# A change to a kernel

A Trainium2 kernel in Tile. Each change is traced through the code before it is run; then its result is given, and at the end why.

## The inputs

From the reference program:

~~~python
D_MODEL = 1024
BATCH = 1
SEQ = 512
DEPTH = 4
GRID_W = 64
CTX_LEN = 256
N_MIXERS = 3
HEAD_DIM = 64
WA_HEADS = D_MODEL // HEAD_DIM
WA_KV_HEADS = WA_HEADS // 4
WA_GROUP = WA_HEADS // WA_KV_HEADS
WINDOW = 128
BLOCK = 128
DA_HEADS = D_MODEL // (2 * HEAD_DIM)
D_FF = 128 * ((8 * D_MODEL // 3 + 127) // 128)
CONV_W = 3
ROPE_BASE = 10000.0
EPS = 1e-6
F32 = jnp.float32
kernel_name = "hybrid_interleaved_dit_trunk"
_drawn_inputs = setup_inputs
def setup_inputs(seed: int = 0) -> dict:
    key = jax.random.key(seed)
    ks = iter(jax.random.split(key, 256))
    def nrm(shape, scale):
        return jax.random.normal(next(ks), shape, F32) * scale
    def gain(n):
        return 1.0 + nrm((n,), 0.02)
    D = D_MODEL
    p = {}
    p["x"] = nrm((BATCH, SEQ, D), 1.0)
    p["c"] = nrm((BATCH, D), 1.0)
    p["ctx"] = nrm((BATCH, CTX_LEN, D), 1.0)
    p["c_ctx"] = nrm((D,), 1.0)
    for i in range(DEPTH):
        kind = i % N_MIXERS
        pre = "l%d_" % i
        p[pre + "ada_w"] = nrm((D, 6 * D), 0.5 * D ** -0.5)
        p[pre + "ada_b"] = nrm((6 * D,), 0.02)
        p[pre + "norm1"] = gain(D)
        p[pre + "norm2"] = gain(D)
        if kind == 0:
            p[pre + "sc_in"] = nrm((D, 3 * D), D ** -0.5)
            p[pre + "sc_conv"] = nrm((CONV_W, D), CONV_W ** -0.5)
            p[pre + "sc_out"] = nrm((D, D), D ** -0.5)
        elif kind == 1:
            p[pre + "wa_qkv"] = nrm((D, (WA_HEADS + 2 * WA_KV_HEADS) * HEAD_DIM), D ** -0.5)
            p[pre + "wa_qnorm"] = gain(HEAD_DIM)
            p[pre + "wa_knorm"] = gain(HEAD_DIM)
            p[pre + "wa_sink"] = nrm((WA_HEADS,), 0.5)
            p[pre + "wa_out"] = nrm((WA_HEADS * HEAD_DIM, D), (WA_HEADS * HEAD_DIM) ** -0.5)
        else:
            p[pre + "da_qkv"] = nrm((D, 3 * D), D ** -0.5)
            p[pre + "da_qnorm"] = gain(HEAD_DIM)
            p[pre + "da_knorm"] = gain(HEAD_DIM)
            p[pre + "da_lq1"] = nrm((HEAD_DIM,), 0.1)
            p[pre + "da_lk1"] = nrm((HEAD_DIM,), 0.1)
            p[pre + "da_lq2"] = nrm((HEAD_DIM,), 0.1)
            p[pre + "da_lk2"] = nrm((HEAD_DIM,), 0.1)
            p[pre + "da_subln"] = gain(2 * HEAD_DIM)
            p[pre + "da_out"] = nrm((D, D), D ** -0.5)
        p[pre + "ffn_up"] = nrm((D, 2 * D_FF), D ** -0.5)
        p[pre + "ffn_conv_w"] = nrm((CONV_W, D_FF), CONV_W ** -0.5)
        p[pre + "ffn_conv_b"] = nrm((D_FF,), 0.02)
        p[pre + "ffn_down"] = nrm((D_FF, D), D_FF ** -0.5)
    return p
def setup_inputs(seed=0):
    import zlib
    import numpy as np
    out = dict(_drawn_inputs(seed))
    spreads = {}
    factors = {'l0_norm1': 3.896,
     'l0_norm2': 8.0,
     'l0_ffn_conv_b': 8.0,
     'l1_ada_b': 2.936,
     'l1_norm1': 8.0,
     'l1_norm2': 8.0,
     'l1_wa_qnorm': 8.0,
     'l1_wa_knorm': 8.0,
     'l1_wa_sink': 8.0,
     'l1_ffn_conv_b': 24.05,
     'l2_norm1': 30.78,
     'l2_norm2': 22.522,
     'l2_da_qnorm': 39.249,
     'l2_da_knorm': 45.543,
     'l2_da_lq1': 16.773,
     'l2_da_lk1': 3.392,
     'l2_da_lq2': 64.0,
     'l2_da_lk2': 5.394,
     'l2_da_subln': 64.0,
     'l2_ffn_conv_b': 32.589,
     'l3_norm1': 5.43,
     'l3_norm2': 64.0,
     'l3_ffn_conv_b': 64.0}
    for name, (base, spread) in spreads.items():
        noise = np.random.default_rng([zlib.crc32(name.encode()), seed]).standard_normal(out[name].shape)
        drawn = base * np.exp(spread * noise) if base else spread * noise
        out[name] = jnp.asarray(drawn.astype(out[name].dtype))
    for name, factor in factors.items():
        out[name] = (out[name] * factor).astype(out[name].dtype)
    return out
~~~

## The kernel

This version passes the check below. Parts that the changes do not touch are left out, as marked.

~~~python
import math
from contextlib import ExitStack
import concourse.bass as bass
import concourse.tile as tile
from concourse import mybir
from concourse.masks import make_identity
F32 = mybir.dt.float32
F32R = mybir.dt.float32r
AF = mybir.ActivationFunctionType
ALU = mybir.AluOpType
AX = mybir.AxisListType
PSUM = bass.MemoryType.PSUM
P = 128
D = 1024
KC = D // P
SEQ = 512
CTX = 256
TOK = SEQ + CTX
D_FF = 2816
NF = D_FF // P
DEPTH = 4
HD = 64
EPS = 1e-6
LAM_INIT = 0.8 - 0.6 * math.exp(-0.3 * 2)
LAT = (0, SEQ, 0)
H0, H1 = (0, SEQ // 2, 0), (0, SEQ // 2, SEQ // 2)
CTXS = (1, CTX, 0)
REGIONS = (CTXS, LAT)
OFF = {0: 0, 1: SEQ}
def parts_of(regions):
    return [q for r in regions for q in ((H0, H1) if r is LAT else (r,))]
GRP = 2
class Trunk:
    def __init__(self, tc, A, out, stop=None):
        self.tc, self.nc, self.A, self.out, self.stop = tc, tc.nc, A, out, stop
        self.xside = "left"
    def plan_weights(self):
        A = self.A
        w = []
        def pairs(n, up, down):
            for kind, c in self.pair_order(n):
                w.extend(up(c) if kind == "up" else [down[c]])
        for l in range(DEPTH):
            if l % 3 == 0:
                win = A[f"l{l}_sc_in"]
                pairs(KC, lambda c: [win[part * KC + c] for part in (1, 2, 0)], A[f"l{l}_sc_out"])
            elif l == 1:
                for grp in (2, 0, 1):
                    for kp in range(KC // 2):
                        w.append(A["l1_wa_qkv"][grp, kp])
                for c in range(KC):
                    w.append(A["l1_wa_out"][c])
            else:
                for grp in (2, 3, 0, 1, 4, 5):
                    for kp in range(KC // 2):
                        w.append(A["l2_da_qkv"][grp, kp])
                for c in range(KC):
                    w.append(A["l2_da_out"][c])
            wup = A[f"l{l}_ffn_up"]
            pairs(NF, lambda f: [wup[NF + f], wup[f]], A[f"l{l}_ffn_down"])
        self.wplan = w
        self.wlimit = len(w)
        self.wpos = 0
        self.wready = []
        self.wraw = []
        self.LA = 4
        self.LR = 7
        self.filler = []
        self.lo_pool = False
    def _fetch(self):
        i = len(self.wraw)
        raw = self.wpool.tile([P, D], F32, name=f"wr{i}", tag="wr", bufs=self.WR)
        self.nc.sync.dma_start(raw, self.wplan[i])
        self.wraw.append(raw)
    def _split(self):
        i = len(self.wready)
        raw = self.wraw[i]
        hi = self.wpool.tile([P, D], F32R, name=f"wh{i}", tag="wh", bufs=self.WS)
        lo = self.wpool.tile([P, D], F32R, name=f"wl{i}", tag="wl", bufs=self.WS)
        self.nc.scalar.copy(hi, raw)
        (self.nc.gpsimd if self.lo_pool else self.nc.vector).tensor_tensor(lo, raw, hi.bitcast(F32), ALU.subtract)
        self.wready.append((hi, lo))
        self.wraw[i] = None
    def prefetch(self, n):
        self.wlimit = len(self.wplan)
        for _ in range(n):
            self._split()
            yield
    def get_w(self, src):
        i = self.wpos
        while len(self.wraw) < min(len(self.wplan), i + self.LR):
            self._fetch()
        while len(self.wready) < min(self.wlimit, i + self.LA + 1):
            self._split()
        assert self.wplan[i] is src or repr(self.wplan[i]) == repr(src)
        self.wpos += 1
        r = self.wready[i]
        self.wready[i] = None
        return r
    def ps(self, name):
        return self.pp.tile([P, 1024], F32, name=name, tag="ps", bufs=2)
    def pb(self, name):
        return self.pp.tile([P, 512], F32, name=name, tag="pb", bufs=4)
    def pt(self, name):
        return self.pp.tile([P, 512], F32, name=name, tag="pb", bufs=4)
    def small(self, n, name):
        return self.cp.tile([P, n], F32, name=name, tag=f"sm{n}", bufs=8)
    def ntmp(self, name, dt=F32):
        return self.cp.tile([P, SEQ], dt, name=name, tag="nt", bufs=4)
    def mm3(self, ps, wh, wl, xh, xl, first, last):
        mm = self.nc.tensor.matmul
        mm(ps, wh, xh, start=first, stop=False)
        mm(ps, wh, xl, start=False, stop=False)
        mm(ps, wl, xh, start=False, stop=last)
    def tr(self, out, x):
        self.nc.tensor.transpose(out.bitcast(F32R), x, self.identr)
    def rstd(self, v, src, n, width):
        nc = self.nc
        nc.vector.tensor_scalar(v, src, 1.0 / width, EPS, ALU.mult, ALU.add)
        r = self.small(n, "rstd")
        nc.gpsimd.tensor_tensor(r, v, self.mhalf[:, :n], ALU.pow)
        return r
    def bcast_cols(self, ps, r, n):
        for t in range(n):
            self.nc.tensor.matmul(ps[:, t * P:(t + 1) * P], r[:, t:t + 1].to_broadcast([P, P]), self.ident,
                                  start=True, stop=True)
    def setup(self, es):
        tc, nc, A = self.tc, self.nc, self.A
        self.cp = cp = es.enter_context(tc.tile_pool(name="const", bufs=1))
        self.pp = es.enter_context(tc.tile_pool(name="psum", bufs=1, space=PSUM))
        self.WR, self.WS = 3, 5
        self.wpool = es.enter_context(tc.tile_pool(name="w", bufs=1))
        pk = cp.tile([P, self.A["pack"].shape[1]], F32, name="pack")
        nc.sync.dma_start(pk, self.A["pack"])
        pos = 0
        def take(*dims):
            nonlocal pos
            n = math.prod(dims)
            v = pk[:, pos:pos + n]
            pos += n
            if len(dims) == 2:
                return v.rearrange("p (a b) -> p a b", b=dims[1])
            return v
        craw = take(KC, 2)
        self.cpair = cp.tile([P, KC, 2], F32, name="csilu")
        nc.scalar.activation(self.cpair, craw, AF.Silu)
        self.ident = cp.tile([P, P], F32, name="ident")
        make_identity(nc, self.ident)
        self.identr = cp.tile([P, P], F32R, name="identr")
        nc.vector.tensor_copy(self.identr, self.ident)
        self.ones = cp.tile([P, P], F32, name="ones")
        nc.gpsimd.memset(self.ones, 1.0)
        self.mhalf = cp.tile([P, 8], F32, name="mhalf")
        nc.gpsimd.memset(self.mhalf, -0.5)
        self.ada_b = [take(6, KC) for _ in range(DEPTH)]
        self.g1 = [take(KC) for _ in range(DEPTH)]
# ... lines 157 to 163 left out
        for l in range(DEPTH):
            for s in ((0, 1) if l < 3 else (0,)):
                self.mods[l, s] = cp.tile([P, 6, KC], F32, name=f"mod{l}_{s}")
        hL = [cp.tile([P, SEQ], F32, name=f"hL{k}") for k in range(KC)]
        self.hC2 = [cp.tile([P, 2, CTX], F32, name=f"hC{k}") for k in range(KC // 2)]
        hC = [self.hC2[k // 2][:, k % 2, :] for k in range(KC)]
        self.h = {0: hL, 1: hC}
    def load_h(self):
        for k in range(KC):
            self.nc.sync.dma_start(self.h[1][k], self.A["ctx"][k])
        for k in range(KC):
            self.nc.sync.dma_start(self.h[0][k], self.A["x"][k])
    def ada_vecs(self, l, m):
        return (0, 1) if l < 2 or (l == 2 and m < 2) else (0,)
    def ada_first(self, m):
        nc = self.nc
        acc = self.ps(f"adaf{m}")
        for k in range(KC):
            raw = self.wpool.tile([P, D], F32, name=f"adaf{m}_{k}", tag="wr", bufs=self.WR)
            nc.sync.dma_start(raw, self.A["l0_ada_w"][k, m])
            for j in (0, 512):
                nc.tensor.matmul(acc[0:2, j:j + 512], self.cpair[:, k, :], raw[:, j:j + 512], start=k == 0, stop=k == KC - 1)
        yield
        row = self.adap.tile([2, D], F32, name=f"adar{m}", tag="acc0", bufs=2)
# ... lines 188 to 195 left out
    def ada_mod(self, l, m):
        nc = self.nc
        vecs = self.ada_vecs(l, m)
        acc = {v: self.adap.tile([P, D], F32, name=f"acc{l}_{m}_{v}", tag=f"acc{v}", bufs=2 - v) for v in vecs}
        raws = []
        def load(k):
            raw = self.adap.tile([P, D], F32, name=f"adaw{l}_{m}_{k}", tag="ar", bufs=2)
            keep(nc.sync.dma_start(raw, self.A[f"l{l}_ada_w"][k, m]))
            raws.append(raw)
        keep = self.tc.keep_in_program_order
        load(0)
        for k in range(KC):
            if k + 1 < KC:
                load(k + 1)
            yield
            raw = raws.pop(0)
            for v in vecs:
                c = self.cpair[:, k, v:v + 1]
                if k == 0:
                    keep(nc.scalar.activation(acc[v], raw, AF.Copy, scale=c))
                else:
                    keep(nc.vector.scalar_tensor_tensor(acc[v], raw, c, acc[v], ALU.mult, ALU.add))
        for v in reversed(vecs):
            nc.gpsimd.partition_all_reduce(acc[v], acc[v], P, bass.bass_isa.ReduceOp.add)
            i = (l * 6 + m) * 2 + v
            nc.gpsimd.dma_start(self.arow[i:i + 1, :], acc[v][0:1, :])
            col = self.small(KC, "acol")
            nc.gpsimd.dma_start(col, self.arow[i].rearrange("(k p) -> p k", p=P))
            nc.vector.tensor_tensor(self.mods[l, v][:, m, :], col, self.ada_b[l][:, m, :], ALU.add)
        for _ in vecs:
            yield
    def ada_run(self, which):
        for l, m in which:
            yield from self.ada_mod(l, m)
    def tick(self, n):
        for _ in range(n):
            if next(self.ada, "end") == "end":
                break
    def norm_steps(self, l, s, second):
# ... lines 235 to 244 left out
        for k in range(KC):
            if k == 0:
                nc.scalar.activation(acc, h[0], AF.Square)
            else:
                sq = self.ntmp("nsq")[:, :T]
                nc.scalar.activation(sq, h[k], AF.Square)
                nc.gpsimd.tensor_tensor(acc, acc, sq, ALU.add)
            yield
        yield
# ... lines 254 to 267 left out
        for k in range(KC):
            t1 = self.cp.tile([P, T], F32, name="nt1", tag="n1", bufs=3)
            nc.vector.scalar_tensor_tensor(t1, h[k], gsc[:, k:k + 1], rb, ALU.mult, ALU.mult)
            hi = xp.tile([P, T], F32R, name=f"xh{sid}_{off}_{k}", tag=f"xh{sid}", bufs=KC * (2 - sid))
            lo = xp.tile([P, T], F32R, name=f"xl{sid}_{off}_{k}", tag=f"xl{sid}", bufs=KC * (2 - sid))
            sh = mod[:, base, k:k + 1]
            nc.scalar.activation(hi, t1, AF.Identity, bias=sh)
            nc.vector.scalar_tensor_tensor(lo, t1, sh, hi.bitcast(F32), ALU.add, ALU.subtract)
            xs.append((hi, lo))
            if k % 2:
                yield
    def project(self, src, xn, parts, name, acc=None):
        (wh, wl), ps = acc or (self.get_w(src), self.ps(name))
        for s in parts:
            sid, T, off = s
            o = ps[:, OFF[sid] + off:OFF[sid] + off + T]
            for k in range(KC):
                xh, xl = xn[s][k]
                w = slice(k * P, (k + 1) * P)
                self.mm3(o, wh[:, w], wl[:, w], xh, xl, k == 0, k == KC - 1)
        return (wh, wl), ps
    def project_two(self, srcs, xn, regions, names, first):
        parts = parts_of(regions)
        if first:
            accs = [self.project(src, xn, parts[:-1], n) for src, n in zip(srcs, names)]
            for src, n, acc in zip(srcs, names, accs):
                yield self.project(src, xn, parts[-1:], n, acc)[1]
        else:
            for src, n in zip(srcs, names):
                yield self.project(src, xn, parts, n)[1]
    def down_steps(self, units, ws, gate, parts, pools):
        nc = self.nc
        n = 0
        for part in parts:
            for oc in range(KC):
                for sid, T, off in part:
                    ps = pools[n % len(pools)]("pd")[:, :T]
                    n += 1
                    for i, u in enumerate(units):
                        xh, xl = [v[:, off:off + T] for v in u[sid]] if (sid, T, off) not in u else u[sid, T, off]
                        w = slice(oc * P, (oc + 1) * P)
                        self.mm3(ps, ws[i][0][:, w], ws[i][1][:, w], xh, xl, i == 0, i == len(ws) - 1)
                    hk = self.h[sid][oc][:, off:off + T]
                    nc.vector.scalar_tensor_tensor(hk, ps, gate[sid][:, oc:oc + 1], hk, ALU.mult, ALU.add)
                    yield
    def begin(self, s):
        if self.next is None or s not in parts_of(self.next[1]):
            return iter(())
        if self.xn_next is None:
            self.close_x()
            self.open_x()
            self.xn_next = {}
        return self.norm_steps(self.next[0], s, self.next[2])
    def boundary(self, seq, gate, before=()):
        prev = list(before)
        for s, units, ws, last in seq:
            nrm = self.begin(s) if last else iter(())
            for _ in self.down_steps(units, ws, gate, [[s]], (self.pt, self.pb)):
                next(nrm, None)
                for g in prev:
                    next(g, None)
            if last:
                for g in prev:
                    for _ in g:
                        pass
                prev = []
            prev.append(nrm)
        for g in prev:
            for _ in g:
                pass
    def timeline(self, tasks, rate):
        live = []
        tasks = sorted(tasks, key=lambda t: t[0])
        at, due, end = 0, 0.0, max(t[1] for t in tasks)
        while at < end:
            while tasks and tasks[0][0] <= at:
                live.append([tasks.pop(0), 0])
            for e in live:
                (b0, b1, n, g), done = e
                want = (at + 1 - b0) * n // (b1 - b0)
                if at + 1 >= b1:
                    for _ in g:
                        pass
                else:
                    for _ in range(want - done):
                        next(g, None)
                    e[1] = want
            live = [e for e in live if at + 1 < e[0][1]]
            due += rate
            self.fill(int(due))
            due -= int(due)
            at += 1
    def fill(self, n):
        while n and self.filler:
            if next(self.filler[0], self) is self:
                self.filler.pop(0)
            else:
                n -= 1
    def pads(self, y, streams):
        self.gp = []
        for i in range(2):
            g = y.tile([P, TOK + 4], F32, name=f"gp{i}")
            for col in (0, SEQ + 1, TOK + 2):
                self.nc.gpsimd.memset(g[:, col:col + 1], 0.0)
            self.gp.append(g)
    def taps(self, y, gp, w, b, n):
        nc = self.nc
        t = y.tile([P, TOK + 2], F32, name="cv", tag="cv", bufs=3)[:, :n]
        if b is None:
            nc.vector.tensor_scalar(t, gp[:, 1:1 + n], w[:, 1:2], 1.0, ALU.mult, ALU.mult)
        else:
            nc.vector.tensor_scalar(t, gp[:, 1:1 + n], w[:, 1:2], b, ALU.mult, ALU.add)
        nc.vector.scalar_tensor_tensor(t, gp[:, 0:n], w[:, 0:1], t, ALU.mult, ALU.add)
        nc.vector.scalar_tensor_tensor(t, gp[:, 2:2 + n], w[:, 2:3], t, ALU.mult, ALU.add)
        return t
    def unit(self, y, t, ps, streams):
        nc = self.nc
        W = sum(T for _, T, _ in streams)
        m = y.tile([P, TOK], F32, name="fm", tag="fm", bufs=2)
        for sid, T, _ in streams:
            o = OFF[sid]
            to = o + sid
            nc.vector.tensor_tensor(m[:, o:o + T], t[:, to:to + T], ps[:, o:o + T], ALU.mult)
        hi = y.tile([P, TOK], F32R, name="mh", tag="mh", bufs=2 * GRP)
        lo = y.tile([P, TOK], F32R, name="ml", tag="ml", bufs=2 * GRP)
        nc.scalar.copy(hi[:, :W], m[:, :W])
        nc.vector.tensor_tensor(lo[:, :W], m[:, :W], hi[:, :W].bitcast(F32), ALU.subtract)
        return {sid: (hi[:, OFF[sid]:OFF[sid] + T], lo[:, OFF[sid]:OFF[sid] + T]) for sid, T, _ in streams}
    def span(self, streams):
        return TOK + 1 if len(streams) == 2 else SEQ
    @staticmethod
    def pair_order(n):
        order = []
        for g in range(0, n - 2, GRP):
            order += [("up", c) for c in range(g, g + GRP)]
            if g:
                order += [("down", c) for c in range(g - GRP, g)]
        return order + [("up", n - 2), ("up", n - 1)] + [("down", c) for c in range(n - 4, n)]
    def pairs(self, n, up, rows, gate, streams, ticks):
        us = {}
        ws = []
        for kind, c in self.pair_order(n):
            if kind == "up":
                us[c] = up(c)
                if c < n - GRP:
                    self.tick(ticks)
                continue
            ws.append(self.get_w(rows[c]))
            if c < n - 4 and len(ws) == GRP:
                for _ in self.down_steps([us.pop(c - 1), us.pop(c)], ws, gate, [list(streams)], (self.pt, self.pb)):
                    pass
                ws = []
        us = [us[c] for c in range(n - 4, n)]
        first, *rest = parts_of(streams)
        seq = [(first, us[:2], ws[:2], False), (first, us[2:], ws[2:], True)]
        self.boundary(seq + [(s, us, ws, True) for s in rest], gate)
    def ffn(self, l, xn, streams, y, ticks=0):
        nc, A = self.nc, self.A
        n = self.span(streams)
        def up(f):
            gp = self.gp[f % 2]
            two = self.project_two([A[f"l{l}_ffn_up"][c] for c in (NF + f, f)], xn, streams, ("pg", "pa"), f == 0)
            pg = next(two)
            for sid, T, _ in streams:
                o = OFF[sid]
                nc.scalar.copy(gp[:, o + sid + 1:o + sid + 1 + T], pg[:, o:o + T])
            t = self.taps(y, gp, self.fcw[l][:, f, :], self.fcb[l][:, f:f + 1], n)
            nc.scalar.activation(t, t, AF.Silu)
            pa = next(two)
            return self.unit(y, t, pa, streams)
        gate = {sid: self.mods[l, sid][:, 5, :] for sid, _, _ in streams}
        self.pairs(NF, up, A[f"l{l}_ffn_down"], gate, streams, ticks)
    def conv_mixer(self, l, xn, streams, y, ticks=0):
        nc, A = self.nc, self.A
        n = self.span(streams)
        W = sum(T for _, T, _ in streams)
        win = A[f"l{l}_sc_in"]
        def up(c):
            gp = self.gp[c % 2]
            two = self.project_two([win[KC + c], win[2 * KC + c]], xn, streams, ("pc", "ph"), c == 0)
            pc = next(two)
            cs = y.tile([P, TOK], F32, name="cs", tag="fm", bufs=2)
            nc.scalar.copy(cs[:, :W], pc[:, :W])
            ph = next(two)
            for sid, T, _ in streams:
                o = OFF[sid]
                nc.vector.tensor_tensor(gp[:, o + sid + 1:o + sid + 1 + T], cs[:, o:o + T], ph[:, o:o + T], ALU.mult)
            t = self.taps(y, gp, self.scw[l][:, c, :], None, n)
            pb = self.project(win[c], xn, parts_of(streams), "pb")[1]
            return self.unit(y, t, pb, streams)
        gate = {sid: self.mods[l, sid][:, 2, :] for sid, _, _ in streams}
        self.pairs(KC, up, A[f"l{l}_sc_out"], gate, streams, ticks)
    def rope_tables(self, l, kind, yt):
        nc, A = self.nc, self.A
        cosf = yt.tile([P, SEQ // P, HD], F32, name=f"cos{l}", tag="pt", bufs=self.PT)
        nc.sync.dma_start(cosf, A["cos"])
        sinf = yt.tile([P, SEQ // P, HD], F32, name=f"sin{l}", tag="pt", bufs=self.PT)
        nc.sync.dma_start(sinf, A["sin"])
        gains = yt.tile([P, 2, 2, HD], F32, name=f"gain{l}")
        nc.sync.dma_start(gains, A[f"l{l}_gain"])
        tabs = {}
        for which, sc in (("q", HD ** -0.5), ("k", 1.0)):
# ... lines 470 to 472 left out
            gc = yt.tile([P, SEQ // P, HD], F32, name=f"gc{l}{which}")
            gs = yt.tile([P, SEQ // P, HD], F32, name=f"gs{l}{which}")
# ... lines 475 to 479 left out
    def qk_post(self, ps, n, tab, tt, out, y):
# ... lines 481 to 495 left out
        u = y.tile([P, 512], F32, name="pu", tag="pt", bufs=self.PT)[:, :n * HD]
        nc.vector.tensor_tensor(u.rearrange("p (h d) -> p h d", d=HD), t0.rearrange("p (h d) -> p h d", d=HD),
                                gc[:, tt, None, :].to_broadcast(sh3), ALU.mult)
        w = y.tile([P, 512], F32, name="pw", tag="pt", bufs=self.PT)[:, :n * HD]
# ... lines 500 to 506 left out
    def tok_x(self, xn, tt):
        s, o = ((H0, H1, CTXS)[tt // 2], tt % 2 * P)
        return [(xh[:, o:o + P], xl[:, o:o + P]) for xh, xl in xn[s]]
    def tok_project(self, srcs, xn, tts, post):
        ws = [self.get_w(s) for s in srcs]
        for i, tt in enumerate(tts):
# ... lines 513 to 515 left out
            for k in range(KC):
                wh, wl = ws[k // 2]
                w = slice((k % 2) * 512, (k % 2) * 512 + 512)
                xh, xl = xs[k]
                mm(o, xh, wh[:, w], start=k == 0, stop=False)
                mm(o, xl, wh[:, w], start=False, stop=False)
                mm(o, xh, wl[:, w], start=False, stop=k == KC - 1)
            post(tt, o)
    def window_gqa(self, xn):
        nc, A = self.nc, self.A
        yc = self.tc.tile_pool(name="y1", bufs=1, side=self.yside)
        y = yc.__enter__()
        NT = TOK // P
        self.PT = 3
        ytc = self.tc.tile_pool(name="yt1", bufs=1, side=self.yside)
# ... lines 531 to 533 left out
        nsink = y.tile([P, 16], F32, name="nsink")
        nc.vector.tensor_scalar(nsink, sink, -1.0, None, ALU.mult)
        identr = self.identr
        kT1 = {0: y.tile([P, 4, SEQ], F32R, name="kT1L"), 1: y.tile([P, 4, CTX], F32R, name="kT1C")}
        kT2 = {0: y.tile([P, 2, SEQ], F32R, name="kT2L"), 1: y.tile([P, 2, CTX], F32R, name="kT2C")}
        vs = [y.tile([P, 4, 2, HD], F32R, name=f"v{t}") for t in range(NT)]
        qraw = [y.tile([P, D], F32, name=f"qraw{t}") for t in range(NT)]
        def rope_tt(tt):
            return tt if tt < SEQ // P else None
        def post_kv(tt, ps):
            pv = ps[:, 256:512].rearrange("p (j d) -> p j d", d=HD)
            nc.scalar.copy(vs[tt][:, :, 0, :], pv)
            nc.vector.tensor_tensor(vs[tt][:, :, 1, :], pv, vs[tt][:, :, 0, :].bitcast(F32), ALU.subtract)
            kr = yt.tile([P, 512], F32, name="kr", tag="pt", bufs=self.PT)[:, :256]
            self.qk_post(ps[:, 0:256], 4, tabs["k"], rope_tt(tt), kr, yt)
            ks = yt.tile([P, 4, 2, HD], F32R, name="ks", tag="pt", bufs=self.PT)
            kl = yt.tile([P, 512], F32R, name="kl", tag="pt", bufs=self.PT)[:, :256]
            k3 = kr.rearrange("p (h d) -> p h d", d=HD)
            nc.scalar.copy(ks, k3[:, :, None, :].to_broadcast([P, 4, 2, HD]))
            nc.vector.tensor_tensor(kl.rearrange("p (h d) -> p h d", d=HD), k3, ks[:, :, 0, :].bitcast(F32), ALU.subtract)
            pt = self.ps("pkt")
            for j in range(4):
                self.tr(pt[:, j * P:(j + 1) * P], ks[:, j].rearrange("p a d -> p (a d)"))
            for j in range(2):
                self.tr(pt[:, 512 + j * P:512 + (j + 1) * P], kl[:, j * P:(j + 1) * P])
            sid, o = (0, tt * P) if tt < SEQ // P else (1, tt * P - SEQ)
            nc.scalar.copy(kT1[sid][:, :, o:o + P], pt[:, 0:512].rearrange("p (j t) -> p j t", j=4))
            nc.scalar.copy(kT2[sid][:, :, o:o + P], pt[:, 512:768].rearrange("p (j t) -> p j t", j=2))
        tts = [4, 5, 0, 1, 2, 3]
        self.tok_project([A["l1_wa_qkv"][2, kp] for kp in range(4)], xn, tts, post_kv)
        for grp in range(2):
            def post_q(tt, ps, grp=grp):
                self.qk_post(ps, 8, tabs["q"], rope_tt(tt), qraw[tt][:, grp * 512:(grp + 1) * 512], yt)
            self.tok_project([A["l1_wa_qkv"][grp, kp] for kp in range(4)], xn, tts, post_q)
        ytc.__exit__(None, None, None)
        self.close_x()
        mc = self.tc.tile_pool(name="mid", bufs=1, side=self.xside)
        mp = mc.__enter__()
        xb = self.open_x()
        self.lo_pool = False
        maskf = xb.tile([P, 384], F32, name="maskf", tag="P", bufs=10)
        nc.gpsimd.memset(maskf, 0.0)
        nc.gpsimd.affine_select(maskf[:, 0:128], maskf[:, 0:128], pattern=[[1, 128]], compare_op=ALU.is_ge,
                                fill=-1.0e30, base=0, channel_multiplier=-1)
        nc.gpsimd.affine_select(maskf[:, 256:384], maskf[:, 256:384], pattern=[[-1, 128]], compare_op=ALU.is_ge,
                                fill=-1.0e30, base=0, channel_multiplier=1)
        mask = xb.tile([P, 384], F32R, name="mask")
        nc.vector.tensor_copy(mask, maskf)
        def pre(j, tt):
            half = j % 2
            qs = self.ntmp("qs", F32R).rearrange("p (h e d) -> p h e d", e=2, d=HD)
            q3 = qraw[tt][:, j * 256:(j + 1) * 256].rearrange("p (h d) -> p h d", d=HD)
            nc.scalar.copy(qs[:, :, half, :], q3)
            nc.vector.tensor_tensor(qs[:, :, 1 - half, :], q3, qs[:, :, half, :].bitcast(F32), ALU.subtract)
            pt = self.pb("pqt")
            for i in range(4):
                self.tr(pt[:, i * P:(i + 1) * P], qs[:, i].rearrange("p a d -> p (a d)"))
            qT = self.ntmp("qT", F32R).rearrange("p (i t) -> p i t", i=4)
            nc.scalar.copy(qT, pt.rearrange("p (i t) -> p i t", i=4))
            return qT
        def keys_of(tt):
            if tt >= SEQ // P:
                return [4, 5], 0, 0
            b0, b1 = max(0, tt - 1), min(SEQ // P - 1, tt + 1)
            return list(range(b0, b1 + 1)) + [4, 5], b0, (b1 - b0 + 1) * P
        def scores(u):
            _, _, tt, j, _, _ = units[u]
            qT = qTs.pop(u)
            plist = pls[u] = []
            hs = slice((j % 2) * HD, (j % 2) * HD + HD)
            keys, b0, nl = keys_of(tt)
            nk = nl + CTX
            lo0 = 512 - nl
            nm = self.small(4, "nm")
            sums = self.small(4, "sums")
            for i in range(4):
                s = self.ps("psS")
                if nl:
                    o = s[:, lo0:512]
                    m0 = (b0 - (tt - 1)) * P
                    nc.tensor.matmul(o, identr, mask[:, m0:m0 + nl], start=True, stop=False)
                    nc.tensor.matmul(o, qT[:, i, :], kT1[0][:, j, b0 * P:b0 * P + nl], start=False, stop=False)
                    nc.tensor.matmul(o, qT[hs, i, :], kT2[0][hs, j // 2, b0 * P:b0 * P + nl], start=False, stop=True)
                o = s[:, 512:768]
                nc.tensor.matmul(o, qT[:, i, :], kT1[1][:, j, :], start=True, stop=False)
                nc.tensor.matmul(o, qT[hs, i, :], kT2[1][hs, j // 2, :], start=False, stop=True)
                sv = s[:, lo0:lo0 + nk]
                hd = 4 * j + i
                nc.vector.tensor_reduce(nm[:, i:i + 1], sv, axis=AX.X, op=ALU.max, negate=True)
                nc.vector.tensor_tensor(nm[:, i:i + 1], nm[:, i:i + 1], nsink[:, hd:hd + 1], ALU.min)
                p = xb.tile([P, 640], F32, name="pP", tag="P", bufs=10)[:, :nk]
                nc.scalar.activation(p, sv, AF.Exp, bias=nm[:, i:i + 1], accum_out=sums[:, i:i + 1])
                plist.append(p)
                yield
                if i == 1 and u + 1 < len(units):
                    qTs[u + 1] = pre(units[u + 1][3], units[u + 1][2])
                    yield
# ... lines 631 to 636 left out
            for i in range(4):
                nc.gpsimd.tensor_scalar(plist[i], plist[i], rs[:, i:i + 1], 1.0, ALU.mult, ALU.mult)
        def values(u):
            pr, s, tt, j, first, last = units[u]
            plist = pls.pop(u)
            if first:
                mids[s] = [mp.tile([P, 4, 256], F32R, name=f"m{x}", tag=f"m{x}", bufs=3) for x in "hl"]
# ... lines 644 to 648 left out
            for n in range(len(keys) + 1):
                if n < len(keys):
# ... lines 651 to 653 left out
                    th = xb.tile([P, 512], F32R, name="aTh", tag="aT", bufs=4)
                    tl = xb.tile([P, 512], F32R, name="aTl", tag="aT", bufs=4)
                    nc.scalar.copy(th, pT)
                    nc.vector.tensor_tensor(tl, pT, th.bitcast(F32), ALU.subtract)
                    ts.append((th, tl))
                    yield
                if n:
                    vw = vs[keys[n - 1]][:, j].rearrange("p a d -> p (a d)")
                    for i, t in enumerate(ts.pop(0)):
                        nc.tensor.matmul(po, vw, t, start=n == 1 and i == 0, stop=n == len(keys) and i == 1)
                    yield
            o = tt % 2 * P
# ... lines 666 to 669 left out
            nc.scalar.copy(mh[hs, :, o:o + P], m[hs])
            nc.gpsimd.tensor_tensor(ml[hs, :, o:o + P], m[hs], mh[hs, :, o:o + P].bitcast(F32), ALU.subtract)
            if last:
                if s is CTXS:
                    ws[pr] = [self.get_w(A["l1_wa_out"][pr * 4 + c]) for c in range(4)]
# ... lines 675 to 687 left out
        at = 0
        for u, (pr, s, tt, j, first, last) in enumerate(units):
            w = 7 if s is CTXS else 12
            nk = len(keys_of(tt)[0])
            tasks.append((at, at + w, 6, scores(u)))
            tasks.append((at + 22, at + w + 22, 2 * nk + 1, values(u)))
# ... lines 694 to 704 left out
    def diff_attn(self, xn):
        nc, A = self.nc, self.A
        yc = self.tc.tile_pool(name="y2", bufs=1, side=self.yside)
        y = yc.__enter__()
        NT = TOK // P
        self.PT = 3
        ytc = self.tc.tile_pool(name="yt2", bufs=1, side=self.yside)
        dr = self.tc.tile_pool(name="vsp", bufs=1, space=bass.MemoryType.DRAM)
        vsp = dr.__enter__().tile([8, P, NT, P], F32, name="vspill")
        nlam = y.tile([P, 1], F32, name="nlam")
        kraw = y.tile([P, NT, D], F32, name="kraw")
        qraw = {}
        for t in range(4):
            qraw[0, t] = self.hC2[t].rearrange("p a t -> p (a t)")
            qraw[1, t] = y.tile([P, 512], F32, name=f"qraw1_{t}")
        yt = ytc.__enter__()
        tabs = self.rope_tables(2, "da", yt)
        lq = yt.tile([P, 4, HD], F32, name="lq", tag="pt", bufs=self.PT)
        nc.sync.dma_start(lq, A["l2_lam"])
        lp = yt.tile([P, 2, HD], F32, name="lp", tag="pt", bufs=self.PT)
# ... lines 725 to 727 left out
        nc.scalar.activation(ls, ls, AF.Exp)
        nc.vector.scalar_tensor_tensor(nlam, ls[:, 1:2], LAM_INIT, ls[:, 0:1], ALU.subtract, ALU.subtract)
        subg = self.subln
        nc.vector.tensor_scalar(subg, subg, 1.0 - LAM_INIT, None, ALU.mult)
        tts = list(range(NT))
        for grp in range(2):
            def post_k(tt, ps, grp=grp):
                self.qk_post(ps, 8, tabs["k"], tt if tt < 4 else None, kraw[:, tt, grp * 512:(grp + 1) * 512], yt)
            self.tok_project([A["l2_da_qkv"][2 + grp, kp] for kp in range(4)], xn, tts, post_k)
        for grp in range(2):
            def post_q(tt, ps, grp=grp):
                self.qk_post(ps, 8, tabs["q"], tt, qraw[grp, tt], yt)
            self.tok_project([A["l2_da_qkv"][grp, kp] for kp in range(4)], xn, tts[:4], post_q)
        states = [dict() for _ in range(8)]
        def kprep(hd):
            cs = slice(hd * P, (hd + 1) * P)
            kT = [y.tile([P, TOK], F32R, name=f"kT{c}", tag="kT", bufs=4) for c in range(2)]
            states[hd].update(kT=kT)
            for t0 in (0, 2, 4):
                ks = y.tile([P, 2, 2, 2, HD], F32R, name="ks", tag="ks", bufs=2)
                k4 = kraw[:, t0:t0 + 2, cs].rearrange("p a (c d) -> p a c d", c=2)
                for c in range(2):
                    nc.scalar.copy(ks[:, :, c, c, :], k4[:, :, c, :])
                    nc.vector.tensor_tensor(ks[:, :, c, 1 - c, :], k4[:, :, c, :], ks[:, :, c, c, :].bitcast(F32), ALU.subtract)
                yield
                pt = self.pb("pkt")
# ... lines 754 to 759 left out
        def vprep(hd):
            vr = xb.tile([P, NT, P], F32, name="vr", tag="vr", bufs=1)
            nc.sync.dma_start(vr, vsp[hd])
            vh = xb.tile([P, NT, P], F32R, name="vh", tag="vhl", bufs=4)
            vl = xb.tile([P, NT, P], F32R, name="vl", tag="vhl", bufs=4)
            yield
            nc.scalar.copy(vh, vr)
            nc.gpsimd.tensor_tensor(vl, vr, vh.bitcast(F32), ALU.subtract)
            states[hd].update(vh=vh, vl=vl)
            yield
        def qprep(hd, tt):
            st = y.tile([P, 3, 2, HD], F32R, name="qst", tag="qst", bufs=2)
            qc = (hd % 4) * P
            q3 = qraw[hd // 4, tt][:, qc:qc + P].rearrange("p (c d) -> p c d", c=2)
            nc.scalar.copy(st[:, 0:2], q3[:, :, None, :].to_broadcast([P, 2, 2, HD]))
            nc.vector.tensor_tensor(st[:, 2], q3, st[:, 0:2, 0, :].bitcast(F32), ALU.subtract)
            pt = self.pb("pqt")
            for c in range(3):
                self.tr(pt[:, c * P:(c + 1) * P], st[:, c].rearrange("p a d -> p (a d)"))
            qT = y.tile([P, 3, P], F32R, name="qT", tag="qT", bufs=2)
            nc.scalar.copy(qT, pt[:, :384].rearrange("p (c t) -> p c t", c=3))
            return qT
        def scores(v):
# ... lines 783 to 791 left out
            for n in range(2):
# ... lines 793 to 797 left out
                for c in range(2):
                    s = self.ps("psS")
                    hs = slice(c * HD, c * HD + HD)
                    for a, b in ((0, 512), (512, 768)):
                        nc.tensor.matmul(s[:, a:b], qT[:, c, :], kT[c][:, a:b], start=True, stop=False)
                        nc.tensor.matmul(s[:, a:b], qT[hs, 2, :], kT[c][hs, a:b], start=False, stop=True)
                    nm = self.small(1, "nm")
                    nc.vector.tensor_reduce(nm, s[:, :TOK], axis=AX.X, op=ALU.max, negate=True)
                    p = xb.tile([P, TOK], F32, name="pP", tag="P", bufs=8)
# ... lines 807 to 814 left out
                nc.vector.scalar_tensor_tensor(rs, rs, nlam, s0[:, tt:tt + 1], ALU.mult, ALU.mult)
                nc.gpsimd.tensor_scalar(pts[1], pts[1], rs, 1.0, ALU.mult, ALU.mult)
                nc.gpsimd.tensor_tensor(pts[0], pts[0], pts[1], ALU.add)
                av.append(pts[0])
        def values(v):
# ... lines 820 to 824 left out
            for n in range(0, NT + 2, 2):
                if n < NT:
# ... lines 827 to 831 left out
                    th = xb.tile([P, 2, 256], F32R, name="aTh", tag="aT", bufs=4)
                    tl = xb.tile([P, 2, 256], F32R, name="aTl", tag="aT", bufs=4)
                    pv = pT.rearrange("p (b t) -> p b t", b=2)
                    nc.scalar.copy(th, pv)
                    nc.vector.tensor_tensor(tl, pv, th.bitcast(F32), ALU.subtract)
                    ts.append((th, tl))
                    yield
# ... lines 839 to 849 left out
        def finish(st):
# ... lines 851 to 858 left out
            nc.vector.scalar_tensor_tensor(e, s0, EPS, s0, ALU.mult, ALU.mult)
            v = self.small(4, "ov")
            nc.vector.scalar_tensor_tensor(v, pss.rearrange("p (t q) -> p t q", q=P)[:, :, 0], 1.0 / P, e, ALU.mult, ALU.add)
            r = self.small(4, "rstd")
            nc.gpsimd.tensor_tensor(r, v, self.mhalf[:, :4], ALU.pow)
            yield
            yield
            pst = self.pb("ops")
            self.bcast_cols(pst, r, 4)
            on = self.ntmp("on")
            nc.vector.scalar_tensor_tensor(on, oraw, subg, pst, ALU.mult, ALU.mult)
            mh = mp.tile([P, SEQ], F32R, name="mh", tag="mh", bufs=3)
            ml = mp.tile([P, SEQ], F32R, name="ml", tag="ml", bufs=3)
            nc.scalar.copy(mh, on)
            nc.vector.tensor_tensor(ml, on, mh.bitcast(F32), ALU.subtract)
            us.append({0: (mh, ml)})
            yield
        gate = {0: self.mods[2, 0][:, 2, :]}
        avs, us = {}, []
        def out_proj(hd):
            ws = [self.get_w(A["l2_da_out"][hd - 1 + i]) for i in range(2)]
            if hd < 7:
                yield from self.down_steps([us.pop(0), us.pop(0)], ws, gate, [[LAT]], (self.pb,))
            else:
                self.last = (us, ws)
        k0 = kprep(0)
        for grp in range(2):
            def post_v(tt, ps, grp=grp):
                vt = yt.tile([P, 4, P], F32, name="vt", tag="pt", bufs=self.PT)
                nc.scalar.copy(vt, ps.rearrange("p (h e) -> p h e", h=4))
                nc.sync.dma_start(vsp[grp * 4:grp * 4 + 4, :, tt, :].rearrange("h p e -> p h e"), vt)
                next(k0, None)
            self.tok_project([A["l2_da_qkv"][4 + grp, kp] for kp in range(4)], xn, tts, post_v)
        ytc.__exit__(None, None, None)
        self.close_x()
        mc = self.tc.tile_pool(name="mid", bufs=1, side=self.xside)
        mp = mc.__enter__()
        xb = self.open_x()
        self.lo_pool = False
        tasks = []
        off = 24
        for v in range(16):
            tasks.append((12 * v, 12 * v + 12, 7, scores(v)))
            tasks.append((12 * v + off, 12 * v + 12 + off, 7, values(v)))
        for hd in range(8):
            if hd:
                tasks.append((24 * hd - 24, 24 * hd, 7, kprep(hd)))
            tasks.append((24 * hd + off - 12, 24 * hd + off, 3, vprep(hd)))
        self.timeline(tasks, 10 / 24)
        self.fill(1000)
        dr.__exit__(None, None, None)
        self.close_x()
        yc.__exit__(None, None, None)
        self.xside = self.yside
        self.boundary([(s, *self.last, True) for s in (H0, H1)], gate)
        mc.__exit__(None, None, None)
    def run(self):
        tc, nc = self.tc, self.nc
        es = ExitStack()
        self.setup(es)
        dp = es.enter_context(tc.tile_pool(name="arow", bufs=1, space=bass.MemoryType.DRAM))
        self.arow = dp.tile([12 * DEPTH, D], F32, name="adarows")
        self.plan_weights()
        adac = tc.tile_pool(name="ada", bufs=1, side=self.yside)
        self.adap = adac.__enter__()
        f1, f0 = self.ada_first(1), self.ada_first(0)
        next(f1)
        self.load_h()
        next(f0)
        next(f1)
        next(f0)
        self.ada = self.ada_run([(0, m) for m in (2, 4, 3)])
        phases = [(0, REGIONS, False), (0, REGIONS, True), (1, REGIONS, False), (1, REGIONS, True),
                  (2, REGIONS, False), (2, (LAT,), True), (3, (LAT,), False), (3, (LAT,), True)]
        self.xc = None
        self.xside = "left"
        self.xn_next = None
        self.next = phases[0]
        for s in parts_of(REGIONS):
            for _ in self.begin(s):
                pass
        for i, (l, streams, second) in enumerate(phases):
            xn, self.xn_next = self.xn_next, None
            self.next = phases[i + 1] if i + 1 < len(phases) else None
            if l % 3 == 0 and not second:
                yc = tc.tile_pool(name=f"y{i}", bufs=1, side=self.yside)
                y = yc.__enter__()
                self.pads(y, streams)
                self.conv_mixer(l, xn, streams, y, ticks=5)
            elif not second:
                self.lo_pool = False
                (self.window_gqa if l == 1 else self.diff_attn)(xn)
                self.lo_pool = False
            else:
                if l % 3:
                    yc = tc.tile_pool(name=f"y{i}", bufs=1, side=self.yside)
                    y = yc.__enter__()
                    self.pads(y, streams)
                if l == 0:
                    self.ada = self.ada_run([(0, 5)] + [(1, m) for m in (1, 0, 2, 4, 3, 5)])
                if l in (1, 2):
                    adac = tc.tile_pool(name=f"ada{l}", bufs=1, side=self.yside)
                    self.adap = adac.__enter__()
                    self.ada = self.ada_run([(l + 1, m) for m in (1, 0, 2, 4, 3, 5)])
                self.ffn(l, xn, streams, y, ticks=4 if l == 0 else 3)
                self.tick(1000)
                if l == 0:
                    self.ada = self.ada_run([(0, 5)] + [(1, m) for m in (1, 0, 2, 4, 3, 5)])
                if l in (1, 2):
                    adac.__exit__(None, None, None)
                yc.__exit__(None, None, None)
                if l == 0:
                    adac.__exit__(None, None, None)
            if self.done(f"{'ffn' if second else 'mix'}{l}"):
                if l % 3 == 0 and not second:
                    yc.__exit__(None, None, None)
                    if l == 0:
                        adac.__exit__(None, None, None)
                break
        self.close_x()
        for k in range(KC):
            nc.sync.dma_start(self.out[k], self.h[0][k])
        if self.stop:
            for k in range(KC):
                nc.sync.dma_start(self.A["dbg"][k], self.h[1][k])
        es.close()
    def open_x(self):
        self.xc = self.tc.tile_pool(name="x", bufs=1, side=self.xside)
        self.xp = self.xc.__enter__()
        return self.xp
    def close_x(self):
        if self.xc is not None:
            self.xc.__exit__(None, None, None)
            self.xc = None
    @property
    def yside(self):
        return "right" if self.xside == "left" else "left"
    def done(self, name):
        return self.stop == name
def _layout(i):
# ... lines 999 to 1001 left out
    C = np.ascontiguousarray
    def chan(v):
        return C(v.reshape(-1, P).T)
# ... lines 1005 to 1009 left out
        def cols(w):
            return C(w.reshape(KC, P, -1, P).transpose(2, 1, 0, 3).reshape(-1, P, D))
        def rows(w):
            return C(w.reshape(-1, P, D))
        def groups(w):
            return C(w.reshape(KC // 2, 2, P, -1, 512).transpose(3, 0, 2, 1, 4).reshape(-1, KC // 2, P, D))
# ... lines 1016 to 1027 left out
    def taps(w):
        return w.reshape(3, -1, P).transpose(2, 1, 0)
    def rep(v):
        return np.broadcast_to(v, (P,) + v.shape)
    def gain(g):
        return rep(np.stack([g, g.reshape(2, 2, HD // 4)[:, ::-1].reshape(HD)]))
    L = range(DEPTH)
# ... lines 1035 to 1054 left out
def kernel(**inputs):
# ... lines 1056 to 1058 left out
    arrays = _layout(inputs)
    nc = bacc.Bacc("TRN2", target_bir_lowering=False, num_devices=1)
    A = {k: nc.dram_tensor(k, v.shape, mybir.dt.from_np(v.dtype), kind="ExternalInput").ap() for k, v in arrays.items()}
    out = nc.dram_tensor("out", (KC, P, SEQ), F32, kind="ExternalOutput").ap()
# ... lines 1063 to 1068 left out
~~~

## The check

Each version is built for the chip and then run in the instruction-level simulator with its race detector on. The run must end, and the outputs must be finite and agree with the reference within bounds. A version can fail by a data race, a semaphore race, a deadlock, NaN or inf, wrong values, a read of memory that it has not written, or a refusal by the build. The simulator fills memory that was never written with NaN and refuses most reads of bytes that still belong to an earlier tile. Tile gives a tile its slot at its first write; tiles of one tag take their slots in the order in which the code first writes them, while other ready work may be reordered; a deadlock over slots is found when the kernel is built.

## Change 1, to the kernel above

~~~diff
--- before.py
+++ after.py
@@ -11,6 +11,7 @@
 AX = mybir.AxisListType
 PSUM = bass.MemoryType.PSUM
 P = 128
+ENGS = (mybir.EngineType.PE,)
 D = 1024
 KC = D // P
 SEQ = 512
@@ -335,7 +336,16 @@
         for g in prev:
             for _ in g:
                 pass
+    def pin(self, start, engs):
+        cur = self.nc.cur_bb.bb.instructions
+        last = {}
+        for i in cur[start:]:
+            if i.engine in engs:
+                if i.engine in last:
+                    self.tc.add_manual_dep(i, last[i.engine].name, mybir.DependencyInfo(mybir.DependencyClass.NoSync, mybir.DependencyReason.DATA), reason="order")
+                last[i.engine] = i
     def timeline(self, tasks, rate):
+        st0 = len(self.nc.cur_bb.bb.instructions)
         live = []
         tasks = sorted(tasks, key=lambda t: t[0])
         at, due, end = 0, 0.0, max(t[1] for t in tasks)
@@ -357,6 +367,7 @@
             self.fill(int(due))
             due -= int(due)
             at += 1
+        self.pin(st0, ENGS)
     def fill(self, n):
         while n and self.filler:
             if next(self.filler[0], self) is self:
@@ -412,7 +423,9 @@
                 if c < n - GRP:
                     self.tick(ticks)
                 continue
+            self.lo_pool = False
             ws.append(self.get_w(rows[c]))
+            self.lo_pool = False
             if c < n - 4 and len(ws) == GRP:
                 for _ in self.down_steps([us.pop(c - 1), us.pop(c)], ws, gate, [list(streams)], (self.pt, self.pb)):
                     pass
~~~

### Trace

1. The diff, hunk by hunk.
 - `ENGS = (mybir.EngineType.PE,)` is a new constant.
 - `pin(start, engs)` walks the traced instructions from `start` and adds a NoSync edge from each PE instruction to the previous PE instruction.
 - `timeline` records `st0` and calls `self.pin(st0, ENGS)` at its end. It touches PE order in `window_gqa` and `diff_attn`, through psum tags `ps` (2) and `pb` (4), `xb` tags `P` and `aT`, the `m*` tags and `wh`/`wl`.
 - In `pairs`, `self.lo_pool = False` is set before and after `get_w`.

2. The `lo_pool` lines. `plan_weights` sets `self.lo_pool = False`, and every printed assignment sets it to False. `_split` therefore still picks `self.nc.vector`, and these two lines change nothing.

3. Direction of the edge. The call is `add_manual_dep(i, last[i.engine].name, ...)`, with the later instruction first. An `issue_after` edge likewise runs from the held instruction to the one it must follow. So `i` follows `last`, and the chain alone has no cycle: PE runs in exactly the order traced. A NoSync edge adds no semaphore and removes no data wait, because the tile dependencies remain. Races are not opened here. PE starts and completes matmuls in program order according to the Trainium skill's TensorE page, so a same-queue edge without a semaphore suits that engine.

4. The remaining question is whether the traced PE order is feasible with the slots. Before the change, ready PE work could overtake blocked PE work. Now a PE instruction that waits for a slot stops all later PE work in the timeline. Any slot freed only by later-traced PE work closes a cycle.

5. Weights. `get_w` fetches up to `i + 6` with `WR` = 3 and splits up to `i + 4` with `WS` = 5. Those writes are on DMA, ScalarE and VectorE, which are not pinned. Split `i + 5` waits for the last matmul that uses weight `i`. The filler list is consumed from `self.filler[0]`, so earlier down steps are traced before those that use later weights. No cycle is visible in that part.

6. Window attention, latent units. `w` = 12, scores run at `[at, at+12)` in 6 steps, and values run at `[at+22, at+34)` in `2*nk+1` = 11 steps for an inner tile (nk = 5).
 - Each score head allocates a `P` tile (bufs=10) written by `Exp`. All four tiles of a unit are read by the transposes of every key and are freed by the last key's transposes, step 8.
 - `want = (at+1-b0)*11//12` reaches 8 at local tick 8, which is time at+30.
 - Unit u+2 starts at at+24. Its steps fall on local ticks 1, 3, 5, 7, 9, 11; step 3 is `pre`, so heads 2 and 3 come at at+31 and at+33.
 - Live tiles before at+30 are 4 + 4 + 2 = 10. That fits exactly, so the latent steady state is feasible in traced order.

7. Window attention, context units. `w = 7 if s is CTXS else 12`, and `keys_of` returns `[4, 5], 0, 0`, so nk = 2 and values has 5 steps. The start offset is still 22. The unit list and the advance of `at` are in left-out lines. The values windows abut only if `at` advances by `w`, and that reading is used below. Four context units belong to one `pr`: tt 4 and 5, and two j.
 - Take context first: scores are u0 [0,7), u1 [7,14), u2 [14,21), u3 [21,28). Values(u0) is [22,29).
 - `P` allocations: u0 takes 1 to 4, u1 takes 5 to 8, u2 takes 9 to 12. `maskf` also used the tag once, but it is free after the `tensor_copy` into `mask`.
 - The 11th tile is head 2 of u2, traced before tick 21. Its `Exp` needs a slot from u0.

8. When u0's tiles are freed. The tiles are read by the PE transposes in `values(u0)`. The lines of that read are partly left out, but `th` copies `pT`, one per key. With 5 steps over 7 ticks, `want` is 0 at tick 22, 1 at tick 23 (key 0) and 2 at tick 24 (key 1). The last read of u0's `P` tiles is therefore traced at tick 24.

9. What PE meets before that. `self.ps("psS")` has bufs=2.
 - Head 2 of u2 takes score tile 11 and its `Exp` waits for a `P` slot, so tile 11 stays held.
 - Head 3 takes tile 12 and is held the same way.
 - u3's first step: `(tick+1-21)*6//7` is 0 at tick 21 and 1 at tick 22. At tick 22 PE has the matmul `nc.tensor.matmul(o, qT[:, i, :], kT1[1][:, j, :], start=True, ...)` into score tile 13.
 - Tile 13 needs tile 11's bank pair, and tile 11 needs its `Exp`.
 - That `Exp` needs u0's `P` slot, whose release needs the key-1 transposes of tick 24.
 - Those transposes are later on PE, and `pin` now puts them behind the tick-22 matmul. The cycle is closed.

10. Could it have existed before the change? The transposes write other psum tiles. Unpinned, they were ready while tile 13's matmul waited, so PE could take them first. Only the new edge removes that escape.

11. Does the cycle depend on context coming first? Take a latent unit L at a, then context c0 at a+12, c1 at a+19, c2 at a+26. L's tiles are freed at about a+30 (nk = 4 for the last latent tile shifts this by little). L, c0 and c1 together want 12 of 10 slots, so heads 2 and 3 of c1 hold both `ps` slots. c2's first matmul is traced at a+27, ahead of the release. The same cycle forms.

12. `diff_attn`: scores are 12 ticks apart, values are offset by 24, and `P` has bufs=8. Parts of both generators are left out, so its balance is not settled here. The window case is met first.

13. Weighing. The pin opens no race and changes no value. It fixes PE to a traced order in which context scores run 22 ticks ahead of their values with 12 tiles wanted from 10 slots. Forecast: the scheduler finds no slot to free and the build reports a deadlock. The remaining doubt lies in the left-out unit list and the advance of `at`.

Verdict before the run: it deadlocks (chance of passing: 12 in 100).

### Result

The version deadlocked.

~~~text
DeadlockException: Deadlock detected!
Tile wh115_10895 (needed by I-10897, InstTensorCopy from kernel.py::81) is waiting for a slot of tag 'wh' of pool 'w' (bufs=5); all of that tag's slots are held by wh110_10179, wh111_10185, wh112_10191, wh113_10197, wh114_10889.
Tile wr118_10899 (needed by I-10900, InstDMACopy from kernel.py::74) is waiting for a slot of tag 'wr' of pool 'w' (bufs=3); all of that tag's slots are held by wr115_10195, wr116_10887, wr117_10893.
Tile psS_10611 (needed by I-10612, InstMatmult from kernel.py::631) is waiting for a slot of tag 'ps' of pool 'psum' (bufs=2); all of that tag's slots are held by psS_10585, psS_10592.
Tile pP_10590 (needed by I-10591, InstActivation from kernel.py::638) is waiting for a slot of tag 'P' of pool 'x' (bufs=10); all of that tag's slots are held by pP_10466, pP_10473, pP_10490, pP_10497, pP_10516, pP_10523, pP_10540, pP_10547, pP_10566, pP_10573.
If the tiles on a line above must be live at the same time, raise bufs= for their tag or give some of them another tag.
  line 1076, in kernel: with tile.TileContext(nc, schedule_with_timeline_sim=True) as tc:
~~~

## Trying a fix

Steps 7 to 9 found it: psS_10611 waits behind psS_10585 and psS_10592, and pP_10590 behind ten held `P` tiles. `pin` keeps the releasing transposes, placed by `at + 22`, behind that matmul. A repair must trace `values` earlier, without more space.

~~~diff
--- before.py
+++ after.py
@@ -704,5 +704,5 @@
             nk = len(keys_of(tt)[0])
             tasks.append((at, at + w, 6, scores(u)))
-            tasks.append((at + 22, at + w + 22, 2 * nk + 1, values(u)))
+            tasks.append((at + 14, at + w + 14, 2 * nk + 1, values(u)))
             at += w
         self.timeline(tasks, 0.25)
~~~

If `at` advances by `w`, context u0 is last read at tick 16, when u2 has at most two tiles: ten slots suffice. Latent scores still end by `at + 12`, before their values; latent tiles are freed at `at + 22`, and the change of stream also stays within ten. No buffer grows. The risk is left-out timing in this list, or a later slot cycle in `diff_attn`; its eight `P` slots likely suffice. Chance of passing: 70 in 100.

The patched version passed the check.

The pinned order now builds and passes, in `window_gqa` and `diff_attn` alike; the patched version was not run on a chip. The patch cures the fault and keeps the pin, giving up 8 ticks of the lead of `scores` over `values`. "A repair must trace `values` earlier" is too strong: later `scores` could open the same gap, and the message also offers to "raise bufs="; neither was tried. The trace had to guess the advance of `at`; the patch's context prints it as `at += w`, while the order of the units is still not printed.

## Why change 1 failed

The stated check decides the case: a tile takes its slot at its first write, so a slot must be freed by work that the engine can reach without that slot. With the chain, traced order on PE becomes such a requirement. Before the change, PE work that was ready could overtake the blocked matmul, and the same slot counts passed. By the printed assignments, all of which set False, the `lo_pool` edits are inert.

On a chip. The build stops while the instructions are being ordered, so no program exists and nothing reaches a chip.

The trace in hindsight. The forecast was right, by the real cause; steps 7 to 9 decided it. Step 7's unit order and advance of `at` rested on left-out lines, and step 8's reading of the release partly did. The ids of the held tiles, which leave no room for a `values` step between them, support context first.

Step 11's case, context units behind a latent one, is not the one that the message shows, so it stays untested at the offset of 22. Step 5 saw no cycle in the weights; the patched version passes with `WR` and `WS` unchanged, so their waits were knock-on. Step 12's doubt about `diff_attn` is closed: the patched version still pins it and passes.

To carry over. When a change fixes one engine's order to the traced order across staggered generators, count the tiles taken before the traced instruction that frees the first. Then check that no earlier instruction on that engine needs, directly or through work on another engine, a slot which only that release can give.
